# A change to a kernel

A Trainium2 kernel in Tile. Each change is traced through the code before it is run; then its result is given, and at the end why.

## The inputs

From the reference program:

~~~python
D_MODEL = 2048
BATCH = 1
SEQ = 256
DEPTH = 2
N_MIXERS = 2
N_SSD_LAYERS = (DEPTH + 1) // 2
N_DSA_LAYERS = DEPTH // 2
DN_ALPHA = (2.0 * DEPTH) ** 0.25
DN_BETA = (8.0 * DEPTH) ** -0.25
LN_EPS = 1e-5
RMS_EPS = 1e-6
SSD_EXPAND = 2
SSD_D_INNER = SSD_EXPAND * D_MODEL
SSD_HEAD_DIM = 64
SSD_N_HEADS = SSD_D_INNER // SSD_HEAD_DIM
SSD_N_GROUPS = 8
SSD_HEADS_PER_GROUP = SSD_N_HEADS // SSD_N_GROUPS
SSD_D_STATE = 128
SSD_D_CONV = 4
SSD_CHUNK = 256
SSD_CONV_DIM = SSD_D_INNER + 2 * SSD_N_GROUPS * SSD_D_STATE
SSD_IN_DIM = SSD_D_INNER + SSD_CONV_DIM + SSD_N_HEADS
SSD_NORM_GROUP = SSD_D_INNER // SSD_N_GROUPS
DSA_N_HEADS = 32
DSA_HEAD_DIM = 128
DSA_WIDTH = DSA_N_HEADS * DSA_HEAD_DIM
DSA_Q_RANK = 512
DSA_KV_RANK = 256
IDX_N_HEADS = 16
IDX_HEAD_DIM = 64
IDX_TOPK = 256
Q_BLOCK = 128
DSA_IN_DIM = DSA_Q_RANK + DSA_KV_RANK + IDX_HEAD_DIM + IDX_N_HEADS + DSA_WIDTH
kernel_name = 'hybrid_ssd_dsa_deepnorm'
~~~

The reference program's inputs, by name, type and shape:

~~~text
x: float32 [1, 256, 2048]
ssd_w_in: float32 [1, 2048, 10304]
ssd_conv_w: float32 [1, 4, 6144]
ssd_conv_b: float32 [1, 6144]
ssd_dt_bias: float32 [1, 64]
ssd_a_log: float32 [1, 64]
ssd_d_skip: float32 [1, 64]
ssd_norm_g: float32 [1, 4096]
ssd_w_out: float32 [1, 4096, 2048]
dsa_w_in: float32 [1, 2048, 4944]
dsa_q_norm_g: float32 [1, 512]
dsa_kv_norm_g: float32 [1, 256]
dsa_w_uq: float32 [1, 512, 4096]
dsa_w_uk: float32 [1, 32, 256, 128]
dsa_w_uv: float32 [1, 32, 256, 128]
dsa_w_idx_q: float32 [1, 512, 1024]
dsa_w_out: float32 [1, 4096, 2048]
ln_g: float32 [2, 2048]
ln_b: float32 [2, 2048]
~~~

## The kernel

This version passes the check below. Parts that the changes do not touch are left out, as marked.

~~~python
import math
from contextlib import ExitStack
import concourse.bass as bass
import concourse.tile as tile
from concourse import mybir
from concourse.masks import make_identity
from concourse._compat import with_exitstack
F32 = mybir.dt.float32
F32R = mybir.dt.float32r
I32 = mybir.dt.int32
AF = mybir.ActivationFunctionType
ALU = mybir.AluOpType
PSUM = bass.MemoryType.PSUM
P = 128
T = 256
D = 2048
KT = D // P
NG = 8
NH1 = 64
NH2 = 32
NIX = 16
ALPHA = 4.0 ** 0.25
LN_EPS = 1e-5
RMS_EPS = 1e-6
ATT_SCALE = 128.0 ** -0.5
BIG = 1.5e38
GONE = -3.4e38
MAGIC = 1597463007.0
S2 = 0.375 ** 0.2
S1 = -(S2 / 2) ** (1 / 3)
MAGIC1 = MAGIC + math.log2(-S1) * 2.0 ** 23 - 2.0 ** 31
PC_CONV = 0
PC_NORM = 240
PC_SKIP = 272
PC_LNG = 304
PC_LNB = 320
PC_QG = 336
PC_KVG = 340
PC_N = 342
RAW = 4
SPLIT = 4
DT_AT = 4
ON_ACT = 1
EARLY = 8
HELD = 6
LAST = 8
AHEAD = 2
MOVING, STILL, KEYS, TWO = range(4)
class Unit:
    def __init__(self, src, width, pe, use):
        self.src, self.width, self.pe, self.use = src, width, pe, use
class Stream:
    def __init__(self, nc, wraw, whi, wlo):
        self.nc, self.wraw, self.whi, self.wlo = nc, wraw, whi, wlo
        self.units, self.starts, self.active, self.behind = [], {}, [], []
        self.raws, self.parts, self.halfway = {}, {}, {}
        self.pos = self.ready = 0
        self.limit = 1 << 30
        self.homes = {}
        self.wide = 0
        self.extra = {}
    def add(self, src, width, pe, use):
        self.units.append(Unit(src, width, pe, use))
        return len(self.units) - 1
    def side(self, i, gen, behind=False):
        self.starts.setdefault(i, []).append((behind, gen))
    def load(self, i):
        if i < len(self.units):
            u = self.units[i]
            r = self.wraw.tile([P, 1024], F32, tag="raw", name=f"raw{i}")
            dst = r[:, :u.width]
            if len(u.src.shape) == 3:
                dst = dst.rearrange("p (b c) -> p b c", b=u.src.shape[1])
            self.nc.sync.dma_start(dst, u.src)
            self.raws[i] = r
    def convert_halves(self, i):
        r = self.raws.pop(i)
        h, l = self.parts[i] = self.places(i)
        for k in range(2):
            c = slice(k * 512, (k + 1) * 512)
            self.nc.scalar.activation(h[:, c], r[:, c], AF.Copy)
            self.nc.vector.tensor_sub(l[:, c], r[:, c], h[:, c].bitcast(F32))
        self.ready += 1
    def convert(self, i, eng, later=False):
        if i < len(self.units):
            u = self.units[i]
            r = self.raws.pop(i)
            h, l = self.places(i)
            r = r[:, :u.width]
            if u.use in (KEYS, TWO):
                r = r.rearrange("p (a b) -> p a b", a=2)
            self.nc.scalar.activation(h, r, AF.Copy)
            self.halfway[i] = l, r, h.bitcast(F32)
            self.parts[i] = (h, l)
        if not later:
            self.finish(i, eng)
    def places(self, i):
        u = self.units[i]
        if i in self.homes:
            pool, o = self.homes[i]
            t = [pool.tile([P, 1088], F32R, tag=k, name=f"{k}{i}") for k in ("hi", "lo")]
        else:
            o = 16 if u.use == STILL else 0
            t = [pool.tile([P, 1088], F32R, tag=k, name=f"{k}{i}")
                 for pool, k in ((self.whi, "hi"), (self.wlo, "lo"))]
        if u.use == KEYS:
            return [a[:, 32:1056].rearrange("p (a b) -> p a b", a=2) for a in t]
        if u.use == TWO:
            return [a[:, o + 16:o + 720].rearrange("p (a b) -> p a b", a=2)[:, :, 0:336] for a in t]
        return [a[:, o:o + u.width] for a in t]
    def finish(self, i, eng):
        if i in self.halfway:
            eng.tensor_sub(*self.halfway.pop(i))
        self.load(i + RAW)
    def start(self, i):
        assert i == self.ready
        self.convert(i, None, later=True)
        self.ready += 1
    def convert_to(self, end, eng=None):
        while self.ready < min(end, self.limit):
            self.convert(self.ready, eng or self.nc.vector)
            self.ready += 1
    def run(self, end):
        while self.pos < end:
            i = self.pos
            self.convert_to(i + SPLIT)
            self.wide = self.extra.get(i, self.wide)
            self.units[i].pe(*self.parts.pop(i))
            for behind, (fn, *a) in self.starts.pop(i, []):
                (self.behind if behind else self.active).append(fn(*a))
            self.active = [g for g in self.active if next(g, self) is not self]
            self.behind = [g for g in self.behind if next(g, self) is not self]
            self.pos += 1
    def drain(self):
        for g in self.active + self.behind:
            for _ in g:
                pass
        self.active, self.behind = [], []
@with_exitstack
def trunk_kernel(ctx: ExitStack, tc: tile.TileContext, x, xt, w1, wdt, dtp, prm, wo1,
                 wkv, wcq, wix, wg, wab, wo2, lnr, out):
    nc = tc.nc
    ctx.enter_context(tc.manual_schedule())
    cpool = ctx.enter_context(tc.tile_pool(name="cpool", bufs=1))
    big = ctx.enter_context(tc.tile_pool(name="big", bufs=1))
    wraw = ctx.enter_context(tc.tile_pool(name="wraw", bufs=RAW))
    whi = ctx.enter_context(tc.tile_pool(name="whi", bufs=SPLIT))
    wlo = ctx.enter_context(tc.tile_pool(name="wlo", bufs=SPLIT))
    dram = ctx.enter_context(tc.tile_pool(name="dram", bufs=1, space=bass.MemoryType.DRAM))
    p_acc = ctx.enter_context(tc.tile_pool(name="p_acc", bufs=3, space=PSUM))
    p_y = ctx.enter_context(tc.tile_pool(name="p_y", bufs=2, space=PSUM))
    p_m = ctx.enter_context(tc.tile_pool(name="p_m", bufs=2, space=PSUM))
    p_s = ctx.enter_context(tc.tile_pool(name="p_s", bufs=1, space=PSUM))
    st = Stream(nc, wraw, whi, wlo)
    v = nc.vector
    def acc_tile(name):
        return p_acc.tile([P, 512], F32, tag="acc", name=name)
    def y_tile(name):
        return p_y.tile([P, 512], F32, tag="y", name=name)
    def m_tile(name):
        return p_m.tile([P, 512], F32, tag="m", name=name)
    def s_tile(name):
        return p_s.tile([P, 512], F32, tag="s", name=name)
    xT = big.tile([P, KT, 2 * T], F32R, tag="A", name="xT")
    scr = big.tile([P, 8192], F32, tag="C", name="scr")
    xr = scr[:, 0:4096].rearrange("p (k t) -> p k t", k=KT)
    w_dt = scr[:, 4096:5120].rearrange("p (k c) -> p k c", k=KT)
    par = cpool.tile([P, PC_N], F32, tag="par", name="par")
    convh = par[:, PC_CONV:PC_CONV + 240]
    dtb = cpool.tile([P, 2], F32, tag="dtb", name="dtb")
    ident = cpool.tile([P, P], F32, tag="ident", name="ident")
    make_identity(nc, ident)
    cmask = cpool.tile([P, 384], F32, tag="cmask", name="cmask")
    nc.gpsimd.memset(cmask, 1.0)
    for a, w in ((0, 256), (256, 128)):
        nc.gpsimd.affine_select(out=cmask[:, a:a + w], in_=cmask[:, a:a + w], pattern=[[1, w]],
                                compare_op=ALU.is_ge, fill=0.0, base=0, channel_multiplier=-1)
    yg = [big.tile([P, KT, 2 * T], F32R, tag="B", name="yg0"), None]
    def rsqrt(pool, dst, val, n, w, tag):
        t = pool.tile([n, w], F32, tag=tag, name=tag)
        v.tensor_scalar(dst.bitcast(I32), val.bitcast(I32), -0.5, MAGIC, op0=ALU.mult,
                        op1=ALU.add)
        for k in range(3):
            v.tensor_mul(t, dst, dst)
            v.scalar_tensor_tensor(t, t, -0.5, val, op0=ALU.mult, op1=ALU.mult)
            v.scalar_tensor_tensor(dst, t, 1.5, dst, op0=ALU.add, op1=ALU.mult)
    def rsqrt1_steps(dst, val, t):
        v.tensor_scalar(dst.bitcast(I32), val.bitcast(I32), -0.5, MAGIC1, op0=ALU.mult,
                        op1=ALU.add)
        yield
        v.tensor_scalar(t, dst, dst, val, op0=ALU.mult, op1=ALU.mult)
# ... lines 192 to 199 left out
    def now(gen):
        for _ in gen:
            pass
    ssd = ExitStack()
    sp1 = ssd.enter_context(tc.tile_pool(name="sp1", bufs=1))
    sp2 = ssd.enter_context(tc.tile_pool(name="sp2", bufs=2))
    sp3 = ssd.enter_context(tc.tile_pool(name="sp3", bufs=3))
    selr = sp1.tile([P, 2, P], F32R, tag="selr", name="selr")
    sel = selr.bitcast(F32)
    nc.gpsimd.tensor_scalar(selr, ident.unsqueeze(1).broadcast_to([P, 2, P]), 0.0, 0.0,
                            op0=ALU.mult, op1=ALU.add)
    for k in range(2):
        nc.gpsimd.tensor_scalar(selr[:, k, k:k + 1], ident[:, 0:1], 0.0, 1.0 / 512.0,
                                op0=ALU.mult, op1=ALU.add)
    acs_d = dram.tile([NH1, T], F32, tag="acs_d", name="acs_d")
    dtk = sp1.tile([P, 2, NH1], F32, tag="dtk", name="dtk")
    ask = sp1.tile([P, 2, NH1], F32, tag="ask", name="ask")
    p_dt = y_tile("p_dt")
    def small(k, n=P):
        return scr[:, 5120 + P * k:5120 + P * k + n]
    def dt_steps():
# ... lines 221 to 246 left out
        v.tensor_tensor_scan(acs, da, da, 0.0, ALU.add, ALU.bypass)
        nc.gpsimd.dma_start(acs_d, acs)
        yield
        yield
        st.wide = 16
        pt = m_tile("p_dtt")
        nc.tensor.transpose(pt[:, 0:P], dtT, ident)
        for h in range(2):
            o = P + h * NH1
            nc.tensor.transpose(pt[:, o:o + NH1], acs[:, h * P:(h + 1) * P],
                                ident[0:NH1, 0:NH1])
        yield
        v.tensor_copy(dtk.rearrange("p a b -> p (a b)"), pt[:, 0:128])
        v.tensor_copy(ask.rearrange("p a b -> p (a b)"), pt[:, 128:256])
        yield
        yg[1] = big.tile([P, KT, 2 * T], F32R, tag="C", name="yg1")
# ... lines 263 to 281 left out
    def times_x(cell, ks, w, c, kt, first=False, last=False):
        for j, k in enumerate(ks):
            n, st.wide = T + st.wide, 0
            nc.tensor.matmul(cell["ps"][:, 0:n], w[:, k * P:(k + 1) * P],
                             xcell[0][:, kt + j, c * T:c * T + n], start=first and j == 0,
                             stop=last and j == len(ks) - 1, skip_group_check=True)
    def stream_both(q):
        def pe(h, l):
            for b, cell in enumerate(two):
                if q == 0:
                    cell["ps"] = acc_tile(f"acc_two{b}")
                ks = range(4 * b, 4 * b + 4)
                times_x(cell, ks, h, 0, 4 * q, first=q == 0)
                times_x(cell, ks, h, 1, 4 * q)
                times_x(cell, ks, l, 0, 4 * q)
        return pe
# ... lines 298 to 315 left out
    G = [dict() for _ in range(NG)]
    MS = {}
    def conv_steps(g, kind, ci, cc, cell):
        ps = cell["ps"][:, 0:T]
        acc = sp3.tile([P, T], F32, tag="cacc", name=f"ca{cc}")
        def w(k):
            return convh[:, cc * 5 + k:cc * 5 + k + 1]
        nc.scalar.activation(acc, ps, AF.Identity, scale=w(3), bias=w(4))
# ... lines 324 to 329 left out
        if kind == "x":
            dst = sp2.tile([P, T], F32, tag="xs", name=f"xs{g}_{ci}", bufs=12)
        else:
            dst = sp1.tile([P, T], F32, tag=kind, name=f"{kind}{g}")
        nc.scalar.activation(dst, acc, AF.Tanh)
        yield
        v.scalar_tensor_tensor(dst, dst, 1.0, acc, op0=ALU.add, op1=ALU.mult)
        G[g][(kind, ci)] = dst
        yield
    def z_steps(g, ci, cell):
        ps = cell["ps"][:, 0:T]
        zs = sp2.tile([P, T], F32, tag="zs", name=f"zs{g}_{ci}", bufs=4)
        nc.scalar.activation(zs, ps, AF.Tanh, scale=0.5)
        yield
        v.scalar_tensor_tensor(zs, zs, 1.0, ps, op0=ALU.add, op1=ALU.mult)
        G[g][("z", ci)] = zs
        yield
    def cb_steps(g):
        pm = m_tile(f"cb{g}")
        b, c = G[g][("B", 0)], G[g][("C", 0)]
        nc.tensor.matmul(pm[:, 0:256], b[:, 0:P], c, start=True, stop=True)
        nc.tensor.matmul(pm[:, 256:384], b[:, P:T], c[:, P:T], start=True, stop=True)
        yield
        cm = sp2.tile([P, 384], F32, tag="cbm", name=f"cbm{g}")
        v.tensor_mul(cm, pm[:, 0:384], cmask)
        G[g]["cbm"] = cm
        yield
    def abc_steps(g, c):
        h = g * 8 + 2 * c
        a = sp3.tile([P, 2, T], F32, tag="abc", name=f"abc{h}")
        nc.gpsimd.dma_start(a, acs_d[h:h + 2, :].rearrange("(o h) t -> o h t", o=1)
                            .broadcast_to([P, 2, T]))
        G[g][("abc", c)] = a
        yield
    def m_steps(g, c):
        a = G[g].pop(("abc", c))
        es = []
        for k in range(2):
            hh = g * 8 + 2 * c + k
            e = sp3.tile([P, 384], F32, tag="E", name=f"E{hh}")
# ... lines 370 to 382 left out
        for k, e in enumerate(es):
            hh = g * 8 + 2 * c + k
            m = sp2.tile([P, 384], F32, tag="M", name=f"M{hh}", bufs=4)
# ... lines 386 to 389 left out
    def xst_steps(g, half):
        xsT = sp2.tile([P, 2, 2, P], F32, tag="xsT", name=f"xsT{g}_{half}")
        st.wide = 96 if g == half == 0 else 0
        pm = m_tile(f"pxs{g}_{half}")
        for c in (0, 1):
            for s in (0, 1):
                o = (2 * s + c) * P
                nc.tensor.transpose(pm[:, o:o + P],
                                    G[g][("x", 2 * half + c)][:, s * P:(s + 1) * P], ident)
        yield
        h0 = g * 8 + 4 * half
# ... lines 401 to 405 left out
    def y_steps(g, half):
        st.wide = 96
        py = y_tile(f"y{g}_{half}")
        xsT = G[g][("xsT", half)]
        ms = [G[g].pop(("M", 2 * half + c)) for c in (0, 1)]
        for c in (0, 1):
            for s in (0, 1):
# ... lines 413 to 420 left out
        for c, vt in enumerate(vts):
            j = PC_SKIP + g * 4 + 2 * half + c
            v.scalar_tensor_tensor(vt, vt, par[:, j:j + 1], py[:, c * T:(c + 1) * T],
                                   op0=ALU.mult, op1=ALU.add)
            v.tensor_mul(vt, vt, G[g].pop(("z", 2 * half + c)))
        yield
        sqs = [sp2.tile([P, T], F32, tag="sq", name=f"sq{g}_{2 * half + c}", bufs=3)
# ... lines 428 to 431 left out
        if half == 0:
            nc.gpsimd.tensor_add(sqs[1], sqs[1], sqs[0])
            G[g]["sq"] = sqs[1]
            return
        for sq in sqs:
            nc.gpsimd.tensor_add(sq, sq, G[g].pop("sq"))
            G[g]["sq"] = sq
        yield
        if g < NG - 2:
            two = [sp1.tile([P, T], F32R, tag=f"sq{t}", name=f"sq{t}{g}") for t in "hl"]
            nc.scalar.activation(two[0], sq, AF.Copy)
            nc.gpsimd.tensor_sub(two[1], sq, two[0].bitcast(F32))
        yield
        b, k = divmod(g, 2)
# ... lines 446 to 455 left out
    def norm_steps(b):
        ms = sp1.tile([2, T], F32, tag="ms", name=f"msv{b}")
        nc.scalar.activation(ms, MS[b][0:2, 0:T], AF.Copy)
        md, rd = (dram.tile([2, T], F32, tag=t, name=f"{t}{b}") for t in ("ms_d", "rs_d"))
        nc.gpsimd.dma_start(md, ms)
        col = sp1.tile([P, 4], F32, tag="col", name=f"col{b}")
        rcl = sp1.tile([P, 4], F32, tag="rcl", name=f"rcl{b}")
        nc.gpsimd.dma_start(col, md.rearrange("g (q j) -> (g q) j", j=4))
        yield
        yield
        yield
        v.tensor_scalar_add(col, col, 4.0 * RMS_EPS)
        rsqrt(sp1, rcl, col, P, 4, "rq")
        nc.gpsimd.dma_start(rd.rearrange("g (q j) -> (g q) j", j=4), rcl)
        rb = sp1.tile([P, 2, T], F32, tag="rb", name=f"rbs{b}")
        nc.gpsimd.dma_start(rb, rd.rearrange("(o g) t -> o g t", o=1).broadcast_to([P, 2, T]))
        yield
        yield
        yield
        fts = {}
        for c in range(10):
            if c > 1:
                cc = 8 * b + c - 2
                dst = yg[cc // 16][:, cc % 16, :]
                v.tensor_sub(dst[:, T:2 * T], fts.pop(c - 2), dst[:, 0:T].bitcast(F32))
            if 0 < c < 9:
                cc = 8 * b + c - 1
                nc.scalar.activation(yg[cc // 16][:, cc % 16, 0:T], fts[c - 1], AF.Copy)
            if c < 8:
                g, cc = 2 * b + c // 4, 8 * b + c
                ft = fts[c] = sp3.tile([P, T], F32, tag="yf", name=f"yf{cc}")
                v.scalar_tensor_tensor(ft, G[g].pop(("x", c % 4)),
                                       par[:, PC_NORM + cc:PC_NORM + cc + 1],
                                       rb[:, c // 4, :], op0=ALU.mult, op1=ALU.mult)
            yield
# ... lines 491 to 518 left out
        def mm(n, kb, h, l, half, part=None, cols=(0, 512), first=0):
            c0, c1 = cols
            ps = cells[n]["ps"][half][:, c0:c1] if part is None else part
            for k in range(2):
                kk = kb * 2 + k
                a = act[kk // 16][:, kk % 16, :]
                ah = a[:, half * P:(half + 1) * P]
                al = a[:, T + half * P:T + (half + 1) * P]
                hs, ls = h[:, k * 512 + c0:k * 512 + c1], l[:, k * 512 + c0:k * 512 + c1]
                nc.tensor.matmul(ps, ah, hs, start=(kk == 2 * first), stop=False)
                nc.tensor.matmul(ps, ah, ls, start=False, stop=False)
                nc.tensor.matmul(ps, al, hs, start=False, stop=(kk == 31))
        held = []
        def unit(n, kb):
            def pe(h, l):
                if kb == 0:
                    mk = (acc_tile, y_tile)[n % 2]
                    cells[n]["ps"] = [mk(f"{name}{n}_{j}") for j in range(2)]
                mm(n, kb, h, l, 0)
                if n == 3 and kb >= 16 - hold:
                    held.append((n, kb, h, l))
                    if kb == 15:
                        tail(cells[n], held, mm)
                else:
                    mm(n, kb, h, l, 1)
# ... lines 544 to 556 left out
    L = {}
    def residual(n, half, cell):
        cs = slice(n * 512, (n + 1) * 512)
        rr = L["r"][:, half, cs]
        v.scalar_tensor_tensor(rr, L["x"][:, half, cs], ALPHA, cell["ps"][half],
                               op0=ALU.mult, op1=ALU.add)
        for k in range(2):
            v.bn_stats(L["st"][:, half, 2 * n + k, :], rr[:, k * T:(k + 1) * T])
        yield
# ... lines 566 to 585 left out
    def load_x(a, b):
        nc.sync.dma_start(xr[:, a:b, :], xt[:, a:b, :])
    def split_x(a, b):
        nc.scalar.activation(xT[:, a:b, 0:T], xr[:, a:b, :], AF.Copy)
        v.tensor_sub(xT[:, a:b, T:2 * T], xr[:, a:b, :], xT[:, a:b, 0:T].bitcast(F32))
    def times_dt(a, b):
        for kt in range(a, b):
            for h in range(2):
                nc.tensor.matmul(p_dt[h * NH1:(h + 1) * NH1, 0:P], w_dt[:, kt, :],
                                 xr[:, kt, h * P:(h + 1) * P], start=(kt == 0),
                                 stop=(kt == KT - 1), skip_group_check=True)
# ... lines 597 to 599 left out
    def zeros(n):
        for _ in range(n):
            nc.tensor.matmul(p_y0[:, 0:256], zero[:, 0:P], zero[:, 0:256], start=True, stop=True)
    p_y0 = y_tile("zeros")
    zeros(6)
    for i in range(4):
        load_x(4 * i, 4 * i + 4)
        if i < 3:
            st.load(i)
    nc.sync.dma_start(w_dt, wdt)
    st.load(3)
    nc.sync.dma_start(par, prm)
    for h in (0, NH1):
        nc.sync.dma_start(dtb[h:h + NH1, :], dtp)
    split_x(0, 2)
    split_x(2, 4)
# ... lines 616 to 633 left out
    d1 = ctx.enter_context(tc.tile_pool(name="d1", bufs=1))
    between = ExitStack()
    wmore = between.enter_context(tc.tile_pool(name="wmore", bufs=6))
    for i in (-2, -1, 0, 1, 2, 3, 8, 9):
        st.homes[n_o1 + i] = wmore, 56
    rx = big.tile([P, 4, D], F32, tag="A", name="rx")
    L["r"], L["x"] = rx[:, 0:2, :], rx[:, 2:4, :]
    x1f = [rx[:, 2 + k, 0:512].rearrange("p (j t) -> p j t", j=4) for k in range(2)]
    L["st"] = d1.tile([P, 2, 8, 6], F32, tag="st", name="st1")
    for n in range(2):
        cs = slice(n * 1024, (n + 1) * 1024)
        nc.gpsimd.dma_start(L["x"][:, :, cs], x[:, cs].rearrange("(h p) c -> p h c", p=P))
    x1_d = dram.tile([P, 2, D], F32, tag="x1_d", name="x1_d")
    def ln_stats(half):
        mv, rs, ve, t = (d1.tile([P, k], F32, tag=f"{t}{half}", name=f"{t}{half}")
                         for t, k in (("mv", 2), ("rs", 1), ("ve", 1), ("t", 1)))
        v.bn_aggr(mv, L["st"][:, half].rearrange("p a b -> p (a b)"))
        v.tensor_scalar_add(ve, mv[:, 1:2], LN_EPS)
        return mv, rs, rsqrt1_steps(rs, ve, t)
    X1 = []
    def stream_tok(kb, width, cell, name, held=None):
        def mm(kb, h, l, half):
            ps = cell["ps"][half][:, 0:width]
            for k in range(2):
                kt = kb * 2 + k
                ah = X1[0][:, kt, half * P:(half + 1) * P]
                al = X1[0][:, kt, T + half * P:T + (half + 1) * P]
                hs, ls = (w[:, k * 512:(k + 1) * 512] if width == 512 else w[:, k, :]
                          for w in (h, l))
                nc.tensor.matmul(ps, ah, hs, start=(kt == 0), stop=False)
                nc.tensor.matmul(ps, ah, ls, start=False, stop=False)
                nc.tensor.matmul(ps, al, hs, start=False, stop=(kt == 15))
# ... lines 666 to 680 left out
    GT = {}
    def gate_steps(h, cell):
        ps, d2 = cell["ps"][:, 0:T], L["d2"]
        if h < 16:
            g = A["gates"][h]
        else:
            g = d2.tile([P, T], F32, tag="gate", name=f"gate{h}", bufs=7)
        nc.scalar.activation(g, ps, AF.Tanh, scale=0.5)
        yield
        v.scalar_tensor_tensor(g, g, 1.0, ps, op0=ALU.add, op1=ALU.mult)
        GT[h] = g
        yield
    def add_gate(h):
        cell = {"x": xcell}
        for half in range(2):
            i = st.add(wg[h * 2 + half], 1024, stream_w(half, cell, f"g{h}"), STILL)
        st.side(i, (gate_steps, h, cell))
    A = {}
    def lat_norm(cell, width, g0, nt, name, dst):
        bs = d1.tile([P, 2, 6], F32, tag=name + "b", name=name + "b")
        mv = d1.tile([P, 2, 2], F32, tag=name + "m", name=name + "m")
        ss = d1.tile([P, 2], F32, tag=name + "s", name=name + "s")
        rs = d1.tile([P, 2], F32, tag=name + "r", name=name + "r")
# ... lines 704 to 717 left out
        for q in range(nt // 2):
            st.wide = 64
            pm = m_tile(f"{name}t{q}")
            for k in range(2):
                for half in range(2):
                    o = k * T + half * P
                    c = (2 * q + k) * P
                    nc.tensor.transpose(pm[:, o:o + P], tok[:, half, c:c + P], ident)
            yield
            for k in range(2):
                kt = 2 * q + k
                gs = par[:, g0 + kt:g0 + kt + 1]
                hi, lo = A[dst][:, kt, 0:T], A[dst][:, kt, T:2 * T]
                nc.scalar.activation(hi, pm[:, k * T:(k + 1) * T], AF.Copy, scale=gs)
                v.scalar_tensor_tensor(lo, pm[:, k * T:(k + 1) * T], gs, hi.bitcast(F32),
                                       op0=ALU.mult, op1=ALU.subtract)
            yield
    def kidx_steps(cell):
        yield
        tok, kd = A["kv"], A["kd"]
        v.tensor_scalar_mul(A["wi"], tok[:, :, 320:336], 0.25 * 0.125)
        for k in range(2):
            v.tensor_copy(kd[:, :, k * 64:(k + 1) * 64], tok[:, :, 256:320])
        yield
        yield
        st.wide = 64
        pm = m_tile("kdt")
        for half in range(2):
            nc.tensor.transpose(pm[:, half * P:(half + 1) * P], kd[:, half, :], ident)
        yield
        v.tensor_copy(A["kp"], pm[:, 0:T])
        yield
    cells = {"kv": {}, "q": {}}
    held = []
    for kb in range(8):
        i = st.add(wcq[kb], 1024, stream_tok(kb, 512, cells["q"], "qp",
                                             held if kb < EARLY else None), MOVING)
    st.side(i, (lat_norm, cells["q"], 512, PC_QG, 4, "q", "cqT"))
    for kb in range(8):
        i = st.add(wkv[kb], 672, stream_tok(kb, 336, cells["kv"], "kvp"), TWO)
    st.side(i, (lat_norm, cells["kv"], 256, PC_KVG, 2, "kv", "ckvT"))
    st.side(i, (kidx_steps, cells["kv"]))
    gates = iter(range(NH2))
    st.extra[len(st.units) + 1] = 96
    for _ in range(3):
        add_gate(next(gates))
    def idx_pe(q, cell):
        def pe(h, l):
            cell["ps"] = acc_tile(f"ix{q}")
            for k in range(2):
                ps = cell["ps"][:, k * T:(k + 1) * T]
                for kt in range(4):
                    o = (k * 4 + kt) * P
                    nc.tensor.matmul(ps, h[:, o:o + P], cqT[:, kt, 0:T], start=(kt == 0), stop=False)
                    nc.tensor.matmul(ps, h[:, o:o + P], cqT[:, kt, T:2 * T], start=False, stop=False)
                    nc.tensor.matmul(ps, l[:, o:o + P], cqT[:, kt, 0:T], start=False, stop=(kt == 3))
        return pe
    def idx_steps(q, cell):
        qx = A["qx"][:, q]
        nc.scalar.activation(qx.rearrange("p a b -> p (a b)"), cell["ps"], AF.Copy)
        yield
        yield
        kp = A["kp"]
        wi = A["wi"]
        sc = A["sc"]
        for k in range(2):
            c = 2 * q + k
            pj = y_tile(f"sa{c}"), m_tile(f"sb{c}")
            for a, w, b, n in ((P, T, 0, T), (0, P, T, P)):
                for j in range(2):
                    js = slice(64 * j, 64 * j + 64)
                    nc.tensor.matmul(pj[j][:, b:b + n], qx[js, k, a:w], kp[js, 0:n],
                                     start=True, stop=True, skip_group_check=True)
            yield
            for j in range(2):
                r = A["ra"][:, k, j * 384:(j + 1) * 384]
                nc.scalar.activation(r, pj[j][:, 0:384], AF.Relu)
            for j in range(2):
                r = A["ra"][:, k, j * 384:(j + 1) * 384]
                hd = 2 * c + j
                for a, b, n, h in ((128, 0, 256, 1), (0, 256, 128, 0)):
                    v.scalar_tensor_tensor(sc[:, a:a + n], r[:, b:b + n], wi[:, h, hd:hd + 1],
                                           sc[:, a:a + n], op0=ALU.mult, op1=ALU.add)
        yield
    def top_steps():
        sc = A["sc"]
        for k in range(8):
            for j, (a, b) in enumerate(((0, 128), (128, 384))):
                m8 = d2.tile([P, 8], F32, tag=f"m8{j}", name=f"m8_{k}_{j}")
                v.max(m8, sc[:, a:b])
                v.match_replace(sc[:, a:b], m8, sc[:, a:b], GONE)
            yield
        v.tensor_scalar(mb, sc, -3.2e38, -BIG, op0=ALU.is_gt, op1=ALU.mult)
        v.tensor_add(mb, mb, A["cb"])
        yield
    for q in range(4):
        cell = {}
        i = st.add(wix[q], 1024, idx_pe(q, cell), STILL)
        st.side(i, (idx_steps, q, cell))
    st.side(i + 5, (top_steps,), behind=True)
    for _ in range(5):
        add_gate(next(gates))
    PR = {}
    def pair_a(p):
        def pe(h, l):
            pk, pv = acc_tile(f"k{p}"), acc_tile(f"v{p}")
            for k in range(2):
                ps = pk[:, k * T:(k + 1) * T]
                for ct in range(2):
                    o = ct * 256 + k * P
                    nc.tensor.matmul(ps, h[:, 0, o:o + P], ckvT[:, ct, 0:T], start=(ct == 0), stop=False)
                    nc.tensor.matmul(ps, h[:, 0, o:o + P], ckvT[:, ct, T:2 * T], start=False, stop=False)
                    nc.tensor.matmul(ps, l[:, 0, o:o + P], ckvT[:, ct, 0:T], start=False, stop=(ct == 1))
            for s in range(2):
                ps = pv[:, s * T:(s + 1) * T]
                for ct in range(2):
                    o = ct * 256
                    ch = ckvT[:, ct, s * P:(s + 1) * P]
                    cl = ckvT[:, ct, T + s * P:T + (s + 1) * P]
                    nc.tensor.matmul(ps, ch, h[:, 1, o:o + T], start=(ct == 0), stop=False)
                    nc.tensor.matmul(ps, ch, l[:, 1, o:o + T], start=False, stop=False)
                    nc.tensor.matmul(ps, cl, h[:, 1, o:o + T], start=False, stop=(ct == 1))
            PR[p] = {"pk": pk, "pv": pv}
        return pe
    def pair_b(p):
        def pe(h, l):
            pq = s_tile(f"q{p}")
            for k in range(2):
                ps = pq[:, k * T:(k + 1) * T]
                for kt in range(4):
                    o = (k * 4 + kt) * P
                    nc.tensor.matmul(ps, h[:, o:o + P], cqT[:, kt, 0:T], start=(kt == 0), stop=False)
                    nc.tensor.matmul(ps, h[:, o:o + P], cqT[:, kt, T:2 * T], start=False, stop=False)
                    nc.tensor.matmul(ps, l[:, o:o + P], cqT[:, kt, 0:T], start=False, stop=(kt == 3))
            PR[p]["pq"] = pq
        return pe
    def evac_steps(p, names):
        for nm in names:
            ps = PR[p]["p" + nm]
            if nm == "v":
                hi, lo = (d2.tile([P, T], F32R, tag=f"hv{k}", name=f"hv{p}_{k}", bufs=3)
                          for k in range(2))
                t = d2.tile([P, T], F32, tag="hv2", name=f"hv{p}_2", bufs=3)
                nc.scalar.activation(hi, ps[:, 0:T], AF.Copy)
                nc.scalar.activation(t, ps[:, T:2 * T], AF.Copy)
                v.tensor_sub(lo, ps[:, 0:T], hi.bitcast(F32))
                PR[p]["v"] = hi, lo, t
                continue
            pp = ps.rearrange("p (k t) -> p k t", k=2)
            w = T if nm == "k" else P
            if nm == "q" and p == 0:
                d2.tile([P, 16], F32, tag="gap2", name="gap2", bufs=1)
            hi, lo = (d2.tile([P, 2, w], F32R, tag=f"h{nm}{k}", name=f"h{nm}{p}_{k}") for k in range(2))
            t = d2.tile([P, 2, P], F32, tag=f"h{nm}2", name=f"h{nm}{p}_2")
            nc.scalar.activation(hi, pp[:, :, T - w:T], AF.Copy)
            v.tensor_sub(lo, pp[:, :, T - w:T], hi.bitcast(F32))
            nc.scalar.activation(t, pp[:, :, 0:P], AF.Copy)
            PR[p][nm] = hi, lo, t
        yield
    def head_steps(h):
        p, k = divmod(h, 2)
        (qh, ql, q1), (kh, kl, k1) = ([a[:, k, :] for a in PR[p][nm]] for nm in "qk")
        vh, vl, v2 = (a[:, k * P:(k + 1) * P] for a in PR[p]["v"])
        pl = y_tile(f"lg{h}")
        nc.tensor.matmul(pl[:, 128:384], qh, kh, start=True, stop=False)
        nc.tensor.matmul(pl[:, 128:384], qh, kl, start=False, stop=False)
        nc.tensor.matmul(pl[:, 128:384], ql, kh, start=False, stop=True)
        nc.tensor.matmul(pl[:, 0:128], q1, k1, start=True, stop=True)
        yield
        lg = d2.tile([P, 384], F32, tag="lg", name=f"lgs{h}")
        mx = d2.tile([P, 2], F32, tag="mx", name=f"mx{h}")
        sm = d2.tile([P, 2], F32, tag="sm", name=f"sm{h}")
        rn = d2.tile([P, 2], F32, tag="rn", name=f"rn{h}")
        parts = ((0, 0, 128), (1, 128, 384))
        for j, a, b in parts:
            v.tensor_tensor_reduce(out=lg[:, a:b], in0=pl[:, a:b], in1=mb[:, a:b],
                                   scale=-ATT_SCALE, scalar=3.0e38, op0=ALU.add, op1=ALU.min,
                                   accum_out=mx[:, j:j + 1])
        yield
        for j, a, b in parts:
            nc.scalar.activation(lg[:, a:b], lg[:, a:b], AF.Exp, scale=-1.0,
                                 bias=mx[:, j:j + 1], accum_out=sm[:, j:j + 1])
        yield
        v.reciprocal(rn, sm)
        for j, a, b in parts:
            v.tensor_scalar(lg[:, a:b], lg[:, a:b], rn[:, j:j + 1], 0.5,
                            op0=ALU.mult, op1=ALU.mult)
        yield
        yield
        pt = m_tile(f"pt{h}")
        for a in (0, 128, 256):
            nc.tensor.transpose(pt[:, a:a + 128], lg[:, a:a + 128], ident)
        yield
        if h == 0:
            d2.tile([P, 48], F32, tag="gap3", name="gap3", bufs=1)
        ph, pl = (d2.tile([P, T], F32R, tag=f"prT{j}", name=f"prT{h}_{j}") for j in range(2))
        p2 = d2.tile([P, P], F32, tag="prT2", name=f"prT{h}_2")
        nc.scalar.activation(ph, pt[:, 0:T], AF.Copy)
        nc.scalar.activation(p2, pt[:, T:384], AF.Copy)
        v.tensor_sub(pl, pt[:, 0:T], ph.bitcast(F32))
        yield
        yield
        po = y_tile(f"o{h}")
        nc.tensor.matmul(po[:, 0:T], vh, ph, start=True, stop=False)
        nc.tensor.matmul(po[:, 0:T], vh, pl, start=False, stop=False)
        nc.tensor.matmul(po[:, 0:T], vl, ph, start=False, stop=False)
        nc.tensor.matmul(po[:, P:T], v2, p2, start=False, stop=True)
        yield
        og = d2.tile([P, T], F32, tag="og", name=f"og{h}")
        v.tensor_mul(og, po[:, 0:T], GT.pop(h))
        if h == 0:
            OG.append(big.tile([P, KT, 2 * T], F32R, tag="A", name="og0"))
        if h == 16:
            OG.append(big.tile([P, KT, 2 * T], F32R, tag="C", name="og1"))
        dst = OG[h // 16][:, h % 16, :]
        yield
        nc.scalar.activation(dst[:, 0:T], og, AF.Copy)
        yield
        v.tensor_sub(dst[:, T:2 * T], og, dst[:, 0:T].bitcast(F32))
        yield
    OG = []
    left = NH2 - 8
    for p in range(NH2 // 2):
        src = wab[2 * p]
        i = st.add(wab[2 * p], 1024, pair_a(p), KEYS)
        st.side(i, (evac_steps, p, ("k", "v")))
        i = st.add(wab[2 * p + 1], 1024, pair_b(p), STILL)
        st.side(i, (evac_steps, p, ("q",)))
        if p == 0:
            st.extra[i + 1] = 64
        st.side(i + 3, (head_steps, 2 * p))
        st.side(i + 5, (head_steps, 2 * p + 1))
        n = (left * (p + 1)) // 16 - (left * p) // 16
        for _ in range(n):
            add_gate(next(gates))
    n_heads = len(st.units)
    def residual2(n, half, cell):
        cs = slice(n * 512, (n + 1) * 512)
        rr = L["r"][:, half, cs]
        v.scalar_tensor_tensor(rr, rr, ALPHA, cell["ps"][half], op0=ALU.mult, op1=ALU.add)
        for k in range(2):
            v.bn_stats(L["st"][:, half, 2 * n + k, :], rr[:, k * T:(k + 1) * T])
        yield
    out_proj(wo2, OG, "o2_", residual2, 13, lambda *a: L["tail2"](*a), LAST)
    pts = {}
    def normed(half, between=()):
        mv, rs, steps = ln_stats(half)
        for step in between:
            next(step, None)
            next(steps, None)
        now(steps)
        for step in between:
            now(step)
        nm = d1.tile([P, 1], F32, tag=f"nm{half}", name=f"nm{half}")
        on_act = ((2,), (1, 3))[half]
        for n in range(4):
            if n == on_act[0]:
                v.scalar_tensor_tensor(nm, mv[:, 0:1], -1.0, rs, op0=ALU.mult, op1=ALU.mult)
            s = L["r"][:, half, n * 512:(n + 1) * 512]
            if n in on_act:
                nc.scalar.activation(s, s, AF.Identity, scale=rs, bias=nm)
            else:
                v.tensor_scalar(s, s, mv[:, 0:1], rs, op0=ALU.subtract, op1=ALU.mult)
    def turn(half, q):
        pts[half, q] = pm = (m_tile, m_tile, s_tile, y_tile)[q](f"x1t{half}{q}")
        for j in range(4):
            kt = 4 * q + j
            nc.tensor.transpose(pm[:, j * P:(j + 1) * P], L["r"][:, half, kt * P:(kt + 1) * P],
                                ident)
    def put(half, q):
        t = x1f[q % 2]
        for j in range(4):
            kt = 4 * q + j
            gs, bs = (par[:, c + kt:c + kt + 1] for c in (PC_LNG, PC_LNB))
            nc.scalar.activation(t[:, j, :], pts[half, q][:, j * P:(j + 1) * P], AF.Identity,
                                 scale=gs, bias=bs)
        hi, lo = (X1[0][:, 4 * q:4 * q + 4, o + half * P:o + (half + 1) * P] for o in (0, T))
        if q < 2:
            v.tensor_copy(hi, t)
        else:
            nc.scalar.activation(hi, t, AF.Copy)
        yield
        v.tensor_sub(lo, t, hi.bitcast(F32))
    def tail1(cell, held, mm):
        st.start(n_o1 + 2)
        st.start(n_o1 + 3)
        now(residual(3, 0, cell))
        normed(0)
        X1.append(big.tile([P, KT, 2 * T], F32R, tag="B", name="x1T"))
        xcell[0] = X1[0]
        for a in held[:4]:
            mm(*a, 1)
        turn(0, 0)
        turn(0, 1)
        mm(*held[4], 1)
        turn(0, 2)
        turn(0, 3)
        mm(*held[5], 1)
        st.limit = n_o1 + EARLY
        st.finish(n_o1 + 2, v)
        st.finish(n_o1 + 3, v)
        now(put(0, 0))
        now(put(0, 1))
        st.convert_to(n_o1 + 5)
        now(residual(3, 1, cell))
        st.convert_to(n_o1 + 6)
        p2, p3 = put(0, 2), put(0, 3)
        def split():
            st.start(n_o1 + 6)
            st.start(n_o1 + 7)
            yield
            st.finish(n_o1 + 6, v)
        normed(1, (p2, p2, p3, p3, split()))
        st.finish(n_o1 + 7, v)
    def early(kb):
        if kb == 6:
            turn(1, 0)
            turn(1, 1)
            now(put(1, 0))
            now(put(1, 1))
        elif kb == 7:
            turn(1, 2)
            turn(1, 3)
            now(put(1, 2))
            now(put(1, 3))
            st.limit = n_o1 + EARLY + 2
            st.convert_to(st.limit)
    L.update(tail1=tail1, early=early)
    st.run(n_o1)
    st.drain()
    sC = big.tile([P, 8192], F32, tag="C", name="sC")
    o = [0]
    def area(*shape):
        n = math.prod(shape)
        t = sC[:, o[0]:o[0] + n]
        o[0] += n
        if len(shape) == 2:
            t = t.rearrange("p (a b) -> p a b", a=shape[0])
        elif len(shape) == 3:
            t = t.rearrange("p (a b c) -> p a b c", a=shape[0], b=shape[1])
        return t
    A.update(kv=area(2, 336), q=area(2, 512), wi=area(2, NIX), kd=area(2, P),
             kp=area(T), qx=area(4, 2, T), ra=area(2, 768), sc=area(384),
             cb=area(384))
    free = area(6, T)
    A["gates"] = ([free[:, k, :] for k in range(6)] + [A["qx"][:, k // 2, k % 2, :] for k in range(8)]
                  + [A["q"][:, 0, k * T:(k + 1) * T] for k in range(2)])
    nc.gpsimd.memset(A["cb"], 0.0)
    for a, w, b in ((0, 128, 0), (128, 256, 128)):
        nc.gpsimd.affine_select(out=A["cb"][:, a:a + w], in_=A["cb"][:, a:a + w],
                                pattern=[[-1, w]], compare_op=ALU.is_ge, fill=-BIG, base=b,
                                channel_multiplier=1)
    nc.gpsimd.tensor_copy(A["sc"], A["cb"])
    st.run(n_o1 + EARLY)
    nc.gpsimd.dma_start(x1_d, L["r"])
    st.run(n_o1 + EARLY + 2)
    between.close()
    lat = ctx.enter_context(tc.tile_pool(name="lat", bufs=1))
    lat.tile([P, 56], F32, tag="gap0", name="gap0")
    cqT = lat.tile([P, 4, 2 * T], F32R, tag="cqT", name="cqT")
    lat.tile([P, 16], F32, tag="gap1", name="gap1")
    ckvT = lat.tile([P, 2, 2 * T], F32R, tag="ckvT", name="ckvT")
    A.update(ckvT=ckvT, cqT=cqT)
    mb = lat.tile([P, 384], F32, tag="mb", name="mb")
    heads = ExitStack()
    d2 = L["d2"] = heads.enter_context(tc.tile_pool(name="d2", bufs=2))
    def x1_steps():
        for n in range(4):
            cs = slice(n * 512, (n + 1) * 512)
            gb = [d2.tile([P, 512], F32, tag=t, name=f"gb{n}_{t}") for t in ("hk0", "hk1")]
            for k in range(2):
                nc.gpsimd.dma_start(gb[k], lnr[k:k + 1, cs].broadcast_to([P, 512]))
            yield
            for op, w in ((v.tensor_mul, gb[0]), (v.tensor_add, gb[1])):
                for half in range(2):
                    r = L["r"][:, half, cs]
                    yield
                    op(r, r, w)
    def last(cell, held, mm):
        r, sts = L["r"], L["st"]
        def mean(half):
            mv, rs, ve, t = (d1.tile([P, k], F32, tag=f"{a}{half}", name=f"{a}{half}")
                             for a, k in (("mv", 2), ("rs", 1), ("ve", 1), ("t", 1)))
            v.bn_aggr(mv, sts[:, half].rearrange("p a b -> p (a b)"))
            v.tensor_scalar_add(ve, mv[:, 1:2], LN_EPS)
            return mv, rs, rsqrt1_steps(rs, ve, t)
        def cut(half, n):
            cs = slice(n * 512, (n + 1) * 512)
            return r[:, half, cs], gbf[:, 0, cs], gbf[:, 1, cs]
        def center(half, n, mv):
            s, g, _ = cut(half, n)
            v.scalar_tensor_tensor(s, s, mv[:, 0:1], g, op0=ALU.subtract, op1=ALU.mult)
        def scale(half, n, rs):
            s, _, b = cut(half, n)
            v.scalar_tensor_tensor(s, s, rs, b, op0=ALU.mult, op1=ALU.add)
            cs = slice(n * 512, (n + 1) * 512)
            nc.sync.dma_start(out[half * P:(half + 1) * P, cs], s)
        def normed2(half):
            mv, rs, steps = mean(half)
            for n in range(4):
                next(steps, None)
                next(steps, None)
                center(half, n, mv)
            now(steps)
            for n in range(4):
                scale(half, n, rs)
        def normed2b():
            mv, rs, steps = mean(1)
            neg = cmask[:, P:2 * P]
            nc.scalar.activation(neg, nident, AF.Copy, scale=mv[:, 0:1])
            for n in range(3):
                for t in turned[n]:
                    nc.tensor.matmul(sums[n], turned[3], t, start=t is turned[n][0], stop=False)
            for t in c3a:
                nc.tensor.matmul(sums[3][:, 0:T], turned[3], t, start=t is c3a[0], stop=False,
                                 skip_group_check=True)
            nc.tensor.matmul(sums[3][:, T:2 * T], ident, c3b, start=False, stop=False,
                             skip_group_check=True)
            for n in range(4):
# ... lines 1137 to 1139 left out
            for n in range(4):
                s, _, b = cut(1, n)
                v.scalar_tensor_tensor(s, sums[n], rs, b, op0=ALU.mult, op1=ALU.add)
                nc.sync.dma_start(out[P:2 * P, n * 512:(n + 1) * 512], s)
        part = m_tile("part")
        k = len(held) - 4
        for a in held[:k]:
# ... lines 1147 to 1153 left out
        normed2(0)
        nident = cmask[:, 0:P]
        nc.scalar.activation(nident, ident, AF.Copy, scale=-1.0)
        v.scalar_tensor_tensor(c3, c3, ALPHA, cell["ps"][1], op0=ALU.mult, op1=ALU.add)
        v.bn_stats(sts[:, 1, 6, :], c3[:, 0:256])
        g3 = cut(1, 3)[1]
        c3a = [wturn.tile([P, T], F32R, tag=f"c3a{k}", name=f"c3a{k}") for k in "hl"]
# ... lines 1161 to 1165 left out
        c3b = wturn.tile([P, T], F32, tag="c3b", name="c3b")
        nc.gpsimd.tensor_mul(c3b, c3[:, 256:512], g3[:, 256:512])
        v.bn_stats(sts[:, 1, 7, :], c3[:, 256:512])
        normed2b()
    L["tail2"] = last
    st.run(n_heads)
    fin = big.tile([P, 4, D], F32, tag="B", name="fin")
    L["r"], gbf = fin[:, 0:2, :], fin[:, 2:4, :]
    nc.gpsimd.dma_start(fin[:, 0:2, :], x1_d)
    st.side(n_heads + 7, (x1_steps,))
    nc.gpsimd.dma_start(gbf, lnr[2:4, :].rearrange("(o h) t -> o h t", o=1).broadcast_to([P, 2, D]))
    st.run(n_heads + 40)
    heads.close()
    wmore = ctx.enter_context(tc.tile_pool(name="wlast", bufs=4))
    for i in range(len(st.units) - 4, len(st.units)):
        st.homes[i] = wmore, 0
    wturn = ctx.enter_context(tc.tile_pool(name="wturn", bufs=1))
    turned = [[cqT[:, n, :], (cqT[:, 3, :], ckvT[:, 0, :], ckvT[:, 1, :])[n]]
              for n in range(3)] + [wturn.tile([P, P], F32R, tag="idr", name="idr")]
    def turned_steps():
        nc.scalar.activation(turned[3], ident, AF.Copy)
        for n in range(3):
            s, g = L["r"][:, 1, n * 512:(n + 1) * 512], gbf[:, 0, n * 512:(n + 1) * 512]
            v.tensor_mul(s, s, g)
            yield
            nc.scalar.activation(turned[n][0], s, AF.Copy)
            yield
            v.tensor_sub(turned[n][1], s, turned[n][0].bitcast(F32))
            yield
    st.side(len(st.units) - 14, (turned_steps,))
# ... lines 1196 to 1199 left out
    def blocks(w, cols):
        k, n = w.shape
        w = w.reshape(k // 256, 2, P, n // cols, cols).transpose(3, 0, 2, 1, 4)
        return w.reshape(-1, P, 2 * cols)
    def columns(w):
        n = w.shape[1]
        return w.reshape(2, 8, P, n // P, P).transpose(3, 0, 2, 1, 4).reshape(-1, P, 1024)
    def chan(a):
        a = a.reshape((-1, P) + a.shape[1:])
        return np.swapaxes(a, 0, 1).reshape(P, -1)
# ... lines 1210 to 1222 left out
    def pairs(w, nk):
        return w.reshape(nk, P, 16, 256).transpose(2, 1, 0, 3)
# ... lines 1225 to 1244 left out
def kernel(**inputs):
    import numpy as _np
    import concourse.bacc as _bacc
    import concourse.tile as _tile
    from concourse import mybir as _mybir
    from concourse.bass_utils import run_bass_kernel_spmd as _run
    nc = _bacc.Bacc("TRN2", target_bir_lowering=False, num_devices=1)
    arrays, args = {}, []
    for name, a in _arrays({k: _np.asarray(a) for k, a in inputs.items()}).items():
        a = _np.ascontiguousarray(a)
        arrays[f"in_{name}_dram"] = a
        args.append(nc.dram_tensor(f"in_{name}_dram", a.shape, _mybir.dt.from_np(a.dtype), kind="ExternalInput").ap())
    args.append(nc.dram_tensor("out_0_dram", (T, D), _mybir.dt.float32, kind="ExternalOutput").ap())
# ... lines 1258 to 1262 left out
~~~

## The check

Each version is built for the chip and then run in the instruction-level simulator with its race detector on. The run must end, and the outputs must be finite and agree with the reference within bounds. A version can fail by a data race, a semaphore race, a deadlock, NaN or inf, wrong values, a read of memory that it has not written, or a refusal by the build. The simulator fills memory that was never written with NaN and refuses most reads of bytes that still belong to an earlier tile. Tile gives a tile its slot at its first write; tiles of one tag take their slots in the order in which the code first writes them, while other ready work may be reordered; a deadlock over slots is found when the kernel is built.

## Change 1, to the kernel above

~~~diff
--- before.py
+++ after.py
@@ -8,6 +8,7 @@
 F32 = mybir.dt.float32
 F32R = mybir.dt.float32r
 I32 = mybir.dt.int32
+U16 = mybir.dt.uint16
 AF = mybir.ActivationFunctionType
 ALU = mybir.AluOpType
 PSUM = bass.MemoryType.PSUM
@@ -902,11 +903,16 @@
         for j, a, b in parts:
             v.tensor_scalar(lg[:, a:b], lg[:, a:b], rn[:, j:j + 1], 0.5,
                             op0=ALU.mult, op1=ALU.mult)
-        yield
-        yield
-        pt = m_tile(f"pt{h}")
-        for a in (0, 128, 256):
-            nc.tensor.transpose(pt[:, a:a + 128], lg[:, a:a + 128], ident)
+        halves = cmask.bitcast(U16)
+        turned = d2.tile([P, 768], U16, tag="ptu", name=f"ptu{h}", bufs=1)
+        nc.gpsimd.tensor_copy(halves.rearrange("p (a t) -> p a t", a=2),
+                              lg.bitcast(U16).rearrange("p (t a) -> p a t", a=2))
+        nc.sync.dma_start_transpose(turned.rearrange("p (k t) -> p k t", k=6), halves)
+        yield
+        yield
+        pt = d2.tile([P, 384], F32, tag="ptf", name=f"ptf{h}", bufs=1)
+        nc.gpsimd.tensor_copy(pt.bitcast(U16).rearrange("p (t a) -> p a t", a=2),
+                              turned.rearrange("p (a t) -> p a t", a=2))
         yield
         if h == 0:
             d2.tile([P, 48], F32, tag="gap3", name="gap3", bufs=1)
@@ -923,8 +929,8 @@
         nc.tensor.matmul(po[:, 0:T], vl, ph, start=False, stop=False)
         nc.tensor.matmul(po[:, P:T], v2, p2, start=False, stop=True)
         yield
-        og = d2.tile([P, T], F32, tag="og", name=f"og{h}")
-        v.tensor_mul(og, po[:, 0:T], GT.pop(h))
+        og = GT.pop(h)
+        v.tensor_mul(og, po[:, 0:T], og)
         if h == 0:
             OG.append(big.tile([P, KT, 2 * T], F32R, tag="A", name="og0"))
         if h == 16:
~~~

### Trace

1. The hunks, in order.
 - Names: adds `U16`.
 - `head_steps`, transpose: three TensorE transposes into `m_tile(f"pt{h}")` go. In their place: a GpSimd copy of `lg`, split into 16-bit halves, into `cmask`; a DMA transpose on the sync queue into `turned` (tag `ptu`, [128, 768] U16, one slot); after two yields, a GpSimd copy that rejoins the halves into `pt` (tag `ptf`, [128, 384] F32, one slot).
 - `head_steps`, gating: tag `og` (two slots of 1024 bytes) goes. `og` is now the gate tile from `GT.pop(h)`, multiplied in place.

2. Index check of the transpose. `halves` holds low halves in columns 0 to 383 and high halves in 384 to 767. Block k of 128 columns lands in `turned[:, k, :]`, so k = 0..2 are the low halves of the three 128-blocks and k = 3..5 the high ones. The second copy writes `pt` word t from `turned` columns t and 384 + t, so `pt[p, 128b + t] = lg[t, 128b + p]`, the same layout as before. On GpSimd a 16-bit integer passes exactly even through fp32, being below 2^24.

3. Operand legality. The Trainium skill's DMA page asks of the transpose: HWDGE issue, an SBUF destination, a 2-byte dtype, a partition count that is a multiple of 16. `nc.sync`, `ptu`, U16 and 128 meet these. GpSimd touches only SBUF here, since `lg`, `cmask`, `turned` and `pt` all live there. All printed transposing DMAs are on the one sync queue, so no second stream is visible.

4. Is `cmask` still needed as a mask? Its printed reader is `v.tensor_mul(cm, pm[:, 0:384], cmask)` in the SSD part, drained by `st.drain()` before the heads. Later, `last` writes `nident = cmask[:, 0:P]` and `neg` before using them. Both are tracked accesses of the same tile, so head h+1 overwriting `cmask` waits for head h's DMA.

5. Timing of heads, in units counted from the first `pair_a`. `n = (24(p+1))//16 - (24p)//16` gives 1 for even p, 2 for odd p. A gate is two units, so pairs take 4 and 6 units. Pair 2m starts at 10m, pair 2m+1 at 10m+4. With pair start B, `pair_b` is B+1, so head 2p starts at B+4 and head 2p+1 at B+6.

 Each unit advances each active generator by one step, oldest first. Steps of a head: 0 logits, 1 scaling, 2 Exp, 3 reciprocal plus DMA, 4 empty, 5 rejoin, 6 `prT`, 7 empty, 8 `po`, 9 multiply into `og`, 10 ScalarE copy of `og`, 11 `v.tensor_sub` from `og`.

6. Do single slots of `ptu` and `ptf` suffice? Heads are at least two units apart. `turned` is written at step 3 and read at step 5; when the next head reaches step 3 the older one is at step 5 and is served earlier in the list. `ptf` is written at 5 and read at 6, before the follower's step 5. Both orders are satisfiable.

7. Space: `ptu` and `ptf` add 1536 + 1536, `og` gives back 2048, net 1024 bytes. Printed tiles in the heads phase:
 - `cpool` 3424, `big` 98304, `wraw` 16384, `whi` and `wlo` 34816, printed `d1` tiles 592, `lat` 14112;
 - `d2` after the change 44464 (before: 43440).
 
 That is 212096 bytes of about 208 KiB. It fits by about 896 bytes, but `d1` may have more in left-out lines of `lat_norm`, so the total cannot be closed fully. No refusal follows from the printed lines.

8. Gate lifetime for h < 16. The gates are slices of `sC`, tag `C`. `OG[1]` takes tag `C` at head 16's step 10. Head 15 (pair 7, B = 34) starts at 40 and last reads its gate at step 11, unit 51. Head 16 (pair 8, B = 40) starts at 44 and first writes `OG[1]` at unit 54. The last read precedes it, so this handover holds.

9. Gate lifetime for h >= 16: does tag `gate`, `bufs=7`, still turn over? Gates 16 to 22 fill the seven slots; gate 23 must take gate 16's slot. Eight gates are added before the pairs, and pairs 0 to 9 add 15 more, so pair 10 adds gate 23. Pair 10 starts at 50, its gate units are 52 and 53, and `st.side(i, (gate_steps, h, cell))` starts at 53. Its first step is `nc.scalar.activation(g, ps, AF.Tanh, scale=0.5)`, the first write, at unit 53.

 Head 16 started at 44, so its step 9 is at 53, step 10 at 54, step 11 at 55. Before the change, gate 16's last read was the multiply at step 9, issued at unit 53 just ahead of gate 23, because head 16 is older in `active`. After it, gate 16 is also read by `nc.scalar.activation(dst[:, 0:T], og, AF.Copy)` at 54 and `v.tensor_sub(dst[:, T:2 * T], og, ...)` at 55.

10. Consequence. Gate 23's Tanh needs the slot, whose release needs the ScalarE copy of unit 54 and the subtraction of unit 55. That copy is behind the Tanh on ScalarE, whose queue the skill's PSUM page calls strict FIFO. The Tanh waits for an instruction behind it. Could a reorder lift the copy ahead? `tc.manual_schedule()` is entered for the whole kernel, which points to code order being kept; the copy does not itself depend on gate 23, so only a reorder would rescue it.

11. The removed `m_tile` lowers pressure on tag `m` and takes no needed wait with it: `ph`, `p2` and the subtraction read `pt`, whose writer is the GpSimd copy. Local `turned` in `head_steps` does not shadow the outer list for other functions.

12. Weighing: values, operands and the `cmask` reuse hold. Space is narrow but shows no overflow. The gate ring of seven slots had no slack at gate 23, and in-place gating lengthens each gate's life by two steps, closing a cycle through ScalarE. The forecast is a deadlock over the `gate` slots, found at build.

Verdict before the run: it deadlocks (chance of passing: 8 in 100).

### Result

The version deadlocked.

~~~text
DeadlockException: Deadlock detected!
Tile gate23_11831 (needed by I-11832, InstActivation from kernel.py::689) is waiting for a slot of tag 'gate' of pool 'd2' (bufs=7); all of that tag's slots are held by gate16_10646, gate17_10842, gate18_11047, gate19_11140, gate20_11336, gate21_11541, gate22_11634.
Tile raw321_11837 (needed by I-11838, InstDMACopy from kernel.py::75) is waiting for a slot of tag 'raw' of pool 'wraw' (bufs=4); all of that tag's slots are held by raw317_11640, raw318_11699, raw319_11751, raw320_11795.
Tile ptf19_11928 (needed by I-11929, InstTensorCopy from kernel.py::914) is waiting for a slot of tag 'ptf' of pool 'd2' (bufs=1); all of that tag's slots are held by ptf18_11823.
Tile g24_11948 (needed by I-11949, InstMatmult from kernel.py::278) is waiting for a slot of tag 'acc' of pool 'p_acc' (bufs=3); all of that tag's slots are held by g23_11753, k11_11839, v11_11840.
If the tiles on a line above must be live at the same time, raise bufs= for their tag or give some of them another tag.
  line 1264, in kernel: with _tile.TileContext(nc) as tc:
~~~

## Trying a fix

Steps 9 and 10 of the trace found this: `gate23_11831` waits at I-11832, its Tanh, for `gate16_10646`, whose copy and subtraction come one and two units later. This repair is to issue both ahead of that Tanh. The `raw`, `ptf` and `acc` lines follow from the stall.

~~~diff
--- before.py
+++ after.py
@@ -937,7 +937,5 @@
             OG.append(big.tile([P, KT, 2 * T], F32R, tag="C", name="og1"))
         dst = OG[h // 16][:, h % 16, :]
-        yield
         nc.scalar.activation(dst[:, 0:T], og, AF.Copy)
-        yield
         v.tensor_sub(dst[:, T:2 * T], og, dst[:, 0:T].bitcast(F32))
         yield
~~~

Every gate now has its last read at step 9, where the kernel before the change had it, so gate 16 is finished at unit 53 ahead of gate 23's Tanh. `OG[1]` is first written at 53, after head 15's last gate read at 49. No bytes are added, whereas an eighth slot needs 1024 against 896 counted free. The DMA transpose, hidden so far by the deadlock, remains the risk; passing is likelier than not. Chance of passing: 72 in 100.

The patched version passed the check.

The pass confirms that ending each gate's use at step 9 breaks the cycle, and that space, transpose and single `ptu` and `ptf` slots hold in the check; the patched version was not run on a chip. It cures the fault and keeps the in-place gating. It gives up the units between multiply, copy and subtraction. By the same count of units an eighth `gate` slot would also break the cycle, if room were found for its 1024 bytes; that was not run.

## Why change 1 failed

A tile's first write waits until every access to the tile that held its slot before is done, so none of those accesses may stand behind that write on its engine, or wait for an instruction that does, as the subtraction on VectorE waits for the copy on ScalarE. The rule comes from the message and the code's order. Before the change a separate `og` tile took the product: the copy and the subtraction read that tile, and gate 16's last read was the multiply, issued just ahead of gate 23's Tanh.

On a chip. The build stops while the instructions are being ordered, so no program exists and nothing reaches a chip.

The trace in hindsight. Steps 9 and 10 decided it, and their numbers hold when recounted: 8 + 15 gates precede pair 10, so it adds gate 23, at units 52 and 53.

Step 10 inferred kept order from `tc.manual_schedule()`; the message bears that out, as no reorder rescued the copy.

Step 7 left space open because of left-out `lat_norm` lines. The patched version allocates the same tiles and builds, so that doubt closes. The sums of step 7 are too low, though: they add bare sizes, while Tile pads each SBUF tile to 32 bytes per partition. Padded, the printed tiles take 212704 bytes and leave about 130 free, not the 896 that step 7 and the fix counted. Its pass also clears, in the simulator, the transpose, the `cmask` reuse and the one-slot `ptu` and `ptf`.

To carry over. When a change drops a temporary and works in place on a tile of a ring, find the tile's new readers and the write that next takes its slot, and check that no reader is queued behind that write on its engine or waits, on any engine, for something that is.
